# A change to a kernel

A Trainium2 kernel in Tile. Each change is traced through the code before it is run; then its result is given, and at the end why.

## The inputs

From the reference program:

~~~python
D_MODEL = 1024
BATCH = 1
SEQ = 512
DEPTH = 1
A_HEADS = 4
A_HEAD_DIM = 128
IDX_HEADS = 8
IDX_DIM = 64
TOPK_MAX = 256
B_HEADS = 4
B_KEY_DIM = 128
B_VAL_DIM = 128
B_CHUNK = 64
C_HEADS = 4
C_Q_RANK = 384
C_KV_RANK = 256
C_NOPE = 128
C_ROPE = 64
C_V = 128
ROPE_THETA = 10000.0
REL_BUCKETS = 32
REL_MAX_DIST = 128
D_FF = -(-8 * D_MODEL // (3 * 256)) * 256
QBLOCK = 128
EPS = 1e-6
N_BRANCH = 3
NEG_BIG = -1e30
LB_FLOOR = 1e-30
A_WIDTH = A_HEADS * A_HEAD_DIM
B_WIDTH = B_HEADS * B_VAL_DIM
C_WIDTH = C_HEADS * C_V
IN_SPLITS = (A_HEADS * A_HEAD_DIM, A_HEAD_DIM, A_HEAD_DIM,
             IDX_HEADS * IDX_DIM, IDX_DIM, IDX_HEADS,
             B_HEADS * B_KEY_DIM, B_HEADS * B_KEY_DIM,
             B_HEADS * B_VAL_DIM, B_HEADS * B_VAL_DIM,
             C_Q_RANK, C_KV_RANK, C_ROPE,
             N_BRANCH * D_MODEL)
IN_COLS = sum(IN_SPLITS)
kernel_name = 'hybrid_dsa_hgrn2_mla_block'
_drawn_inputs = setup_inputs
def setup_inputs(seed: int = 0) -> dict:
    key = jax.random.key(seed)
    ks = jax.random.split(key, 24)
    f32 = jnp.float32
    res_scale = (2 * DEPTH) ** -0.5
    def dense(k, shape, fan_in, scale=1.0):
        return jax.random.normal(k, shape, f32) * (scale * fan_in ** -0.5)
    def gain(k, shape):
        return 1.0 + 0.02 * jax.random.normal(k, shape, f32)
    x = jax.random.normal(ks[0], (BATCH, SEQ, D_MODEL), f32)
    offset = jax.random.randint(ks[1], (BATCH, 1), 0, 4096, dtype=jnp.int32)
    positions = offset + jnp.arange(SEQ, dtype=jnp.int32)[None, :]
    return {
        'x': x,
        'positions': positions,
        'w_in': dense(ks[2], (DEPTH, D_MODEL, IN_COLS), D_MODEL),
        'w_up_a': dense(ks[3], (DEPTH, A_WIDTH, D_MODEL), A_WIDTH),
        'w_up_b': dense(ks[4], (DEPTH, B_WIDTH, D_MODEL), B_WIDTH),
        'w_up_c': dense(ks[5], (DEPTH, C_WIDTH, D_MODEL), C_WIDTH),
        'w_out': dense(ks[6], (DEPTH, D_MODEL, D_MODEL), D_MODEL, res_scale),
        'mla_q_norm': gain(ks[7], (DEPTH, C_Q_RANK)),
        'mla_w_qb': dense(ks[8], (DEPTH, C_Q_RANK, C_HEADS * (C_NOPE + C_ROPE)), C_Q_RANK),
        'mla_kv_norm': gain(ks[9], (DEPTH, C_KV_RANK)),
        'mla_w_kvb': dense(ks[10], (DEPTH, C_KV_RANK, C_HEADS * (C_NOPE + C_V)), C_KV_RANK),
        'hgrn_lb_logits': 0.5 * jax.random.normal(ks[11], (DEPTH, B_HEADS * B_KEY_DIM), f32),
        'hgrn_out_norm': gain(ks[12], (DEPTH, B_VAL_DIM)),
        'rel_bias': 0.5 * jax.random.normal(ks[13], (REL_BUCKETS, A_HEADS), f32),
        'attn_norm': gain(ks[14], (DEPTH, D_MODEL)),
        'ffn_norm': gain(ks[15], (DEPTH, D_MODEL)),
        'w_ffn_gate': dense(ks[16], (DEPTH, D_MODEL, D_FF), D_MODEL),
        'w_ffn_up': dense(ks[17], (DEPTH, D_MODEL, D_FF), D_MODEL),
        'w_ffn_down': dense(ks[18], (DEPTH, D_FF, D_MODEL), D_FF, res_scale),
        'final_norm': gain(ks[19], (D_MODEL,)),
    }
def setup_inputs(seed=0):
    import zlib
    import numpy as np
    out = dict(_drawn_inputs(seed))
    spreads = {}
    factors = {'mla_q_norm': 8.0,
     'mla_kv_norm': 8.0,
     'hgrn_out_norm': 8.0,
     'attn_norm': 4.17,
     'ffn_norm': 5.267,
     'final_norm': 8.049,
     'rel_bias': 2.987}
    for name, (base, spread) in spreads.items():
        noise = np.random.default_rng([zlib.crc32(name.encode()), seed]).standard_normal(out[name].shape)
        drawn = base * np.exp(spread * noise) if base else spread * noise
        out[name] = __import__('jax').numpy.asarray(drawn.astype(out[name].dtype))
    for name, factor in factors.items():
        out[name] = (out[name] * factor).astype(out[name].dtype)
    return out
~~~

## The kernel

This version passes the check below. Parts that the changes do not touch are left out, as marked.

~~~python
from contextlib import ExitStack
import numpy as np
import concourse.bass as bass
import concourse.tile as tile
from concourse import mybir
from concourse._compat import with_exitstack
F32 = mybir.dt.float32
F32R = mybir.dt.float32r
I32 = mybir.dt.int32
I8 = mybir.dt.int8
BF16 = mybir.dt.bfloat16
AF = mybir.ActivationFunctionType
ALU = mybir.AluOpType
PSUM = bass.MemoryType.PSUM
T = 512
NT = 4
D = 1024
NF = 22
NG = 37
WARM = 11
PLAIN = (0, 1, 2, 13)
SLACK = 500.0
EPS = 1e-6
NEG = -1e30
GONE = -3e38
INV_FREQ = ['0x1.0000000000000p+0', '0x1.7ff2220000000p-1', '0x1.1feb340000000p-1', '0x1.afd1360000000p-2',
# ... lines 27 to 30 left out
            '0x1.9e7c6e0000000p-9', '0x1.36d21a0000000p-9', '0x1.d22a500000000p-10', '0x1.5d931c0000000p-10',
            '0x1.0624de0000000p-10', '0x1.8929180000000p-11', '0x1.26d42c0000000p-11', '0x1.ba2e4c0000000p-12',
            '0x1.4b96be0000000p-12', '0x1.f150280000000p-13', '0x1.74eea60000000p-13', '0x1.17a8e40000000p-13']
TWO_PI = (6.28125, 0.0019378662109375, -2.559031372584286e-06)
INV_TWO_PI = 0.15915494309189535
ROUND = 12582912.0
LOG_STEP = 7.694373607635498
LOG_SCALE = 0.0625 * float(np.exp(-0.504 / LOG_STEP))
PI_F = 3.1415925
C_AQ, C_AK, C_AV, C_IQ, C_IK, C_BQ, C_BF, C_BI, C_BG, C_CQ, C_CKV, C_KPE, C_G = (
    0, 512, 640, 768, 1280, 1352, 1864, 2376, 2888, 3400, 3784, 4040, 4104)
def _consts():
    f = np.zeros((128, 512 + 32), np.float32)
    p = np.arange(128)
    f[:, 384:512] = np.where(p[None, :] <= p[:, None], 0.0, NEG)
    f[:, 512:544] = np.array([float.fromhex(v) for v in INV_FREQ], np.float32)[None, :]
    lv = np.zeros((128, 5, 16), np.int32)
    q = np.arange(32)
    for n in range(5):
        h = 1 << n
        s, t = p[:, None] % 32, q[q % (2 * h) >= h][None, :]
        lv[:, n] = (s // (2 * h) == t // (2 * h)) & (s % (2 * h) < h)
    return f, lv.reshape(128, 80)
class Buf:
    def __init__(self, plan, cls, shape, dt, name):
        self.cls, self.shape, self.dt = cls, tuple(shape), dt
        self.slot, self.real, self.left, self.free_at, self.log = None, None, 0, 0.0, []
        plan.count += 1
        self.name = f"{name}_{plan.count}"
class View:
    def __init__(self, buf, idx, steps=()):
        self.buf, self.idx, self.steps = buf, idx, steps
    @property
    def shape(self):
        return (128,) + self.idx.shape
    def __getitem__(self, key):
        key = key if isinstance(key, tuple) else (key,)
        return View(self.buf, self.idx[key[1:]], self.steps + (lambda a: a[key],))
    def rearrange(self, pattern, **sizes):
        left, right = (p.strip() for p in pattern.split("->"))
        def groups(side):
            out, depth = [], None
            for w in side.replace("(", " ( ").replace(")", " ) ").split()[1:]:
                if w == "(":
                    depth = []
                elif w == ")":
                    out.append(depth)
                    depth = None
                elif depth is not None:
                    depth.append(w)
                else:
                    out.append([w])
            return out
        known = dict(sizes)
        for grp, n in zip(groups(left), self.idx.shape):
            for w in grp:
                if w in known:
                    n //= known[w]
            for w in grp:
                known.setdefault(w, n)
        atoms = [w for grp in groups(left) for w in grp]
        order = [atoms.index(w) for grp in groups(right) for w in grp]
        idx = self.idx.reshape([known[w] for w in atoms]).transpose(order)
        idx = idx.reshape([int(np.prod([known[w] for w in grp])) for grp in groups(right)])
        return View(self.buf, idx, self.steps + (lambda a: a.rearrange(pattern, **sizes),))
    def part(self, a, b):
        return View(self.buf, self.idx, self.steps + (lambda v: v[a:b],))
    def bitcast(self, dt):
        return View(self.buf, self.idx, self.steps + (lambda a: a.bitcast(dt),))
    def to_broadcast(self, shape):
        return View(self.buf, np.broadcast_to(self.idx, shape[1:]), self.steps + (lambda a: a.to_broadcast(shape),))
    def real(self):
        b = self.buf
        if b.real is None:
            pool, tag = b.slot
            b.real = pool.tile([128, *b.shape], b.dt, tag=tag, name=b.name)
        a = b.real
        for s in self.steps:
            a = s(a)
        return a
class Op:
    __slots__ = ("choices", "prio", "deps", "users", "ready", "bufs", "start", "end", "engine", "late")
TABLES = (AF.Exp, AF.Ln, AF.Sigmoid, AF.Silu, AF.Sin)
class Plan:
    LIMIT = {"sw": 18, "sf": 5, "fs": 8, "mm": 4, "up": 2, "ot": 2, "s": 3, "t": 3, "wh": 2, "wl": 2, "whx": 1, "wlx": 1,
             "sm": 5, "pT": 5, "mux": 5, "dist": 1, "bucket": 1, "bits": 1, "ah": 5, "al": 5}
    def __init__(self, slots):
        self.slots, self.ops, self.shift, self.count, self.gate = slots, [], 0, 0, None
    def tile(self, cls, shape, dt=F32, name="", tag=None):
        b = Buf(self, cls, shape, dt, name)
        b.tag = tag or cls
        return View(b, np.arange(int(np.prod(shape))).reshape(shape))
    def engine(self, name):
        plan = self
        class E:
            def __getattr__(self, method):
                return lambda *a, **k: plan.add([(name, method, a, k)])
        return E()
    def add(self, choices):
        op = Op()
        op.choices, op.prio = choices, self.shift + len(self.ops)
        op.deps, op.users, op.ready, op.bufs, op.late = set(), [], 0.0, [], 0
        _, method, a, k = choices[0]
        args = list(a) + list(k.values())
        outs = [k[n] for n in ("out", "accum_out") if n in k]
        if "out" not in k:
            outs.append(a[0])
        for v in args:
            if not isinstance(v, View):
                continue
            write = any(v is o for o in outs)
            b = v.buf
            mask = 0
            for i in np.unique(v.idx // 64) if b.cls != "bank" else (0,):
                mask |= 1 << int(i)
            keep = []
            for other, m, w in b.log:
                if m & mask and (write or w) and other is not op:
                    op.deps.add(other)
                if not (write and m | mask == mask):
                    keep.append((other, m, w))
            keep.append((op, mask, write))
            b.log = keep
            if b not in op.bufs:
                op.bufs.append(b)
                b.left += 1
        if self.gate:
            op.deps.add(self.gate)
        for d in op.deps:
            d.users.append(op)
        op.late = len(op.deps)
        self.ops.append(op)
        return op
    @staticmethod
    def cost(engine, method, a, k):
# ... lines 166 to 171 left out
        if engine == "PE":
            rhs = a[2]
            n = rhs.idx.size
            if method == "transpose":
                return 109.0
            if rhs.buf.dt == F32R:
                return n / 2.4 + 3 if n >= 256 else n * 4 / 2.4
            return n * 4 / 2.4
        if engine == "ACT":
            return n / 1.2 + (52 if psum else 93) + 93 * sum(isinstance(k.get(x), View) for x in ("scale", "bias")) + (92 if "accum_out" in k else 0)
        if engine == "DVE":
            if method == "reciprocal":
                return n * 8 / 0.96 + 68
            one = method in ("tensor_copy", "tensor_scalar") and not psum
            return n / (1.92 if one else 0.96) + 68 + (60 if method == "scalar_tensor_tensor" else 0)
        if method == "tensor_tensor" and k.get("op") == ALU.pow:
            return 165.0 * n + 300
        if method == "tensor_scalar":
            return n * 2.5 + 176 if k["op0"] in (ALU.is_le, ALU.is_equal, ALU.is_ge) else n * 0.832 + 162
        return n * 2.105 + 147
    def run(self):
        LAT = {"PE": 190.0, "SP": 0.0}
        engines = ("PE", "DVE", "ACT", "Pool", "SP")
        clock = {e: 0.0 for e in engines}
        avail = {e: [] for e in engines}
        dma, table = 0.0, None
        for op in self.ops:
            if not op.late:
                for c in op.choices:
                    avail[c[0]].append(op)
        order = []
        free = {c: [(0.0, s) for s in v] for c, v in self.slots.items()}
        held = {}
        left = len(self.ops)
        queue = sorted((o for o in self.ops if o.choices[0][0] == "SP"), key=lambda o: o.prio)
        def room(op):
            t = 0.0
            for b in op.bufs:
                if b.slot is None:
                    if not free[b.cls] or held.get(b.tag, 0) >= self.LIMIT.get(b.tag, 99):
                        return None
                    t = max(t, min(f for f, _ in free[b.cls]))
            return t
        while left:
            best = None
            for e in engines:
                tf = clock[e]
                opts = []
                for op in avail[e] if e != "SP" else queue[0:1]:
                    if op.late:
                        continue
                    r = room(op)
                    if r is not None:
                        opts.append((max(tf, op.ready, r), op.prio, op))
                if not opts:
                    continue
                o = min(opts, key=lambda o: o[:2])
                if best is None or o[0] < best[0]:
                    best = (o[0], e, o[2])
# ... lines 231 to 241 left out
            if e == "ACT" and len(c[2]) > 2 and c[2][2] in TABLES and c[2][2] != table:
                table = c[2][2]
                dur += 1280.0
            if e == "SP":
                queue.pop(0)
                clock[e] = start + 460.0
                dma = max(dma, start + 1100.0) + dur
                end = dma + 910.0
            else:
# ... lines 251 to 253 left out
                avail[x[0]].remove(op)
            for b in op.bufs:
                if b.slot is None:
                    i = min(range(len(free[b.cls])), key=lambda i: free[b.cls][i][0])
                    b.slot = free[b.cls].pop(i)[1]
                    held[b.tag] = held.get(b.tag, 0) + 1
                b.left -= 1
                b.free_at = max(b.free_at, end + LAT.get(e, 130.0))
                if not b.left:
                    free[b.cls].append((b.free_at, b.slot))
                    held[b.tag] -= 1
            for u in op.users:
                same = any(x[0] == e for x in u.choices)
                u.ready = max(u.ready, end + (0.0 if same and e == "PE" else LAT.get(e, 130.0)) + (
                    SLACK if not same and u.choices[0][0] == "PE" else 0.0))
                u.late -= 1
                if not u.late:
                    for x in u.choices:
                        avail[x[0]].append(u)
            order.append((op, c))
            left -= 1
        return order
    def emit(self, nc):
        real = {"PE": nc.tensor, "DVE": nc.vector, "ACT": nc.scalar, "Pool": nc.gpsimd, "SP": nc.sync}
        fix = lambda v: v.real() if isinstance(v, View) else v
        for op, (e, method, a, k) in self.run():
            getattr(real[e], method)(*[fix(v) for v in a], **{n: fix(v) for n, v in k.items()})
@with_exitstack
def block_kernel(ctx: ExitStack, tc: tile.TileContext, x, positions, w_in, w_up_a, w_up_b, w_up_c, w_out, mla_q_norm,
                 mla_w_qb, mla_kv_norm, mla_w_kvb, hgrn_lb_logits, hgrn_out_norm, rel_bias, attn_norm, ffn_norm,
                 w_ffn_gate, w_ffn_up, w_ffn_down, final_norm, consts_f, consts_i, out):
    nc = tc.nc
    slots = {}
    for cls, n in (("st", 24), ("raw", 3), ("big", 10), ("hT", 2), ("g", NG), ("bank", 8)):
        pool = ctx.enter_context(tc.tile_pool(name="p_" + cls, bufs=1, **(dict(space=PSUM) if cls == "bank" else {})))
        slots[cls] = [(pool, f"{cls}{i}") for i in range(n)]
    cpool = ctx.enter_context(tc.tile_pool(name="cpool", bufs=1))
    plan = Plan(slots)
    V, A, P, PE, SP = (plan.engine(e) for e in ("DVE", "ACT", "Pool", "PE", "SP"))
    names = [0]
    def nm(s):
        names[0] += 1
        return f"{s}{names[0]}"
    def g(shape=(128, 512), dt=F32, name="g"):
        return plan.tile("g", shape[1:], dt, name)
    def o8(dt=F32R, name="o8"):
        return plan.tile("big", (4, 512), dt, name, tag="o8")
    def st(n=1, name="st"):
        return plan.tile("st", (n,), F32, name)
    def const(shape, dt=F32, name="c"):
        v = plan.tile(nm("const"), shape, dt, name)
        slots[v.buf.cls] = [(cpool, v.buf.cls)]
        v.buf.left = 1
        return v
    def bank(tag, shape=(128, 512)):
        return plan.tile("bank", shape[1:], F32, "ps", tag=tag)
    f32 = lambda ap: ap.bitcast(F32)
    def bcast(ap_1d, n):
        return bass.AP(tensor=ap_1d.tensor, offset=ap_1d.offset, ap=[[0, 128], [1, n]])
    xt = []
    def load_x(t):
        xa = g(name="xa")
        xb = g(name="xb")
        SP.dma_start(xa, x[0, t * 128:(t + 1) * 128, 0:512])
        SP.dma_start(xb, x[0, t * 128:(t + 1) * 128, 512:1024])
        xt.append((xa, xb))
    ident = const((128,), F32, "ident")
    P.memset(ident, 0.0)
    P.affine_select(out=ident, in_=ident, compare_op=ALU.not_equal, fill=1.0, base=0, pattern=[[-1, 128]],
                    channel_multiplier=1)
    warm = bank("t")
    for _ in range(WARM):
        PE.matmul(warm[:, 0:128], ident, ident, start=True, stop=True)
    mhalf = const((8,), F32, "mhalf")
    P.memset(mhalf, -0.5)
    load_x(0)
    gn = (g(name="gna"), g(name="gnb"))
    for i in range(2):
        SP.dma_start(gn[i], bcast(attn_norm[0, i * 512:(i + 1) * 512], 512))
    class W:
        pass
    def unit(segs, kt, width, tag=""):
        w = W()
        w.kt = kt
        w.hi = plan.tile("big", (kt, width), F32R, "whi", tag="wh" + tag)
        w.lo = plan.tile("big", (kt, width), F32R, "wlo", tag="wl" + tag)
        kk = max(1, min(kt, 1024 // width))
        while kt % kk:
            kk -= 1
        for k0 in range(0, kt, kk):
            n = min(kk, kt - k0)
            raw = plan.tile("raw", (n, width), F32, "raw")
            for src, c0 in segs:
                cols = src.shape[-1] if len(src.shape) == 2 else src.shape[-1] * src.shape[-2]
                s = src[k0 * 128:(k0 + n) * 128]
                if len(src.shape) == 2:
                    SP.dma_start(raw[:, :, c0:c0 + cols], s.rearrange("(k p) c -> p k c", p=128))
                else:
                    for k in range(n):
                        SP.dma_start(
                            raw[:, k, c0:c0 + cols].rearrange("p (a b) -> p a b", b=src.shape[-1]),
                            s[k * 128:(k + 1) * 128])
            A.copy(w.hi[:, k0:k0 + n], raw)
            V.tensor_sub(w.lo[:, k0:k0 + n], raw, f32(w.hi[:, k0:k0 + n]))
        return w
    def mm3(o, lh, ll, rh, rl, first, last):
        PE.matmul(o, lh, rh, start=first, stop=False)
        PE.matmul(o, lh, rl, start=False, stop=False)
        PE.matmul(o, ll, rh, start=False, stop=last)
    def colsA(o, w, c0, h, kt, tt=slice(0, 512)):
        for k in range(kt):
            mm3(o[:, tt], w.hi[:, k, c0:c0 + 128], w.lo[:, k, c0:c0 + 128], h[0][:, k, tt], h[1][:, k, tt], k == 0,
                k == kt - 1)
    def rowsB(o, h, t, w, c0, n, kt, k0=0, first=True, last=True):
        tt = slice(t * 128, (t + 1) * 128)
        for k in range(kt):
            mm3(o, h[0][:, k0 + k, tt], h[1][:, k0 + k, tt], w.hi[:, k, c0:c0 + n], w.lo[:, k, c0:c0 + n],
                first and k == 0, last and k == kt - 1)
    def rstd(m, n, name="r"):
        r = st(n, name)
        P.tensor_tensor(r, m, mhalf[:, 0:n], op=ALU.pow)
        return r
    def rms2(ss, name):
        m = st(1, "ms")
        V.scalar_tensor_tensor(m, ss[:, 0:1], EPS, ss[:, 1:2], op0=ALU.add, op1=ALU.add)
        return rstd(m, 1, name)
    def rms(ss, n, name):
        m = st(n, "ms")
        V.tensor_scalar(m, ss, EPS, None, op0=ALU.add)
        return rstd(m, n, name)
    def split_ps(hi_ap, lo_ap, pst):
        A.copy(hi_ap, pst)
        V.tensor_sub(lo_ap, pst, f32(hi_ap))
    hT = (plan.tile("hT", (8, 512), F32R, "hT_hi"), plan.tile("hT", (8, 512), F32R, "hT_lo"))
# ... lines 388 to 405 left out
    def src(c0, n):
        return wi[:, c0:c0 + n]
# ... lines 408 to 414 left out
    def rows_group(segs, width, put):
        pst = [bank("mm") for _ in range(NT)]
        nk = min(8, 2048 // width)
        while 8 % nk:
            nk -= 1
        for k0 in range(0, 8, nk):
            w = unit([(s[k0 * 128:(k0 + nk) * 128], c) for s, c in segs], nk, width)
            for t in range(NT):
                rowsB(pst[t][:, :width], hT, t, w, 0, width, nk, k0=k0, first=k0 == 0, last=k0 + nk == 8)
        for t in range(NT):
            put(t, pst[t])
    ikh = g(dt=F32R, name="ikh")
    ikl = (g(dt=F32R, name="ike"), g(dt=F32R, name="iko"))
    def two_parts(hi, los, pt, tt):
        A.copy(hi[:, tt], pt)
        for e, lo in enumerate(los):
            a, b = (0, 64) if e == 0 else (64, 128)
            V.tensor_sub(lo[:, tt].part(a, b), pt.part(a, b), f32(hi[:, tt]).part(a, b))
    def zeros(los):
        for e, lo in enumerate(los):
            for c in range(0, 512, 256):
                A.copy(lo[:, c:c + 256].part(*((64, 128), (0, 64))[e]), cm[:, 0:256].part(*((64, 128), (0, 64))[e]))
    def put1(t, p):
        A.copy(va[:, t], p[:, 0:128])
        ikz = g((128, 2, 64), name="ikz")
        for e in range(2):
            A.copy(ikz[:, e], p[:, 128:192])
        A.copy(iw[:, t], p[:, 192:200])
        A.copy(kpn[:, t], p[:, 200:264])
        pt = bank("t", (128, 128))
        PE.transpose(pt, ikz.rearrange("p a b -> p (a b)"), ident)
        two_parts(ikh, ikl, pt, slice(t * 128, (t + 1) * 128))
    def put4(t, p):
        cq[t] = g((128, 384), name="cq")
        A.copy(cq[t], p[:, 0:384])
    def put3(t, p):
        ckk[t] = g((128, 256), name="ckk")
        A.copy(ckk[t], p[:, 0:256])
    cqp = [bank("mm") for _ in range(NT)]
    wcq = []
    def cq_half(e):
        wcq.append(unit([(src(C_CQ, 384)[512 * e:512 * e + 512], 0)], 4, 384))
    def cq_mm(t, e):
        rowsB(cqp[t][:, :384], hT, t, wcq[e], 0, 384, 4, k0=4 * e, first=e == 0, last=e == 1)
# ... lines 459 to 481 left out
    SP.dma_start(invf, consts_f[:, 512:544])
    ci = const((5, 16), I8, "ci")
    cw = g((128, 5, 16), I32, "cw")
    SP.dma_start(cw.rearrange("p a b -> p (a b)"), consts_i)
    A.copy(ci, cw)
    id32 = const((1, 32), F32, "id32")
    for i in range(4):
        A.copy(id32[:, 0].part(32 * i, 32 * i + 32), ident[:, 32 * i:32 * i + 32].part(32 * i, 32 * i + 32))
    pos_i = const((4,), I32, "pos_i")
    SP.dma_start(pos_i, positions[0].rearrange("(a p) -> p a", p=128))
    posr_i = g(dt=I32, name="posr_i")
    SP.dma_start(posr_i, bass.AP(tensor=positions.tensor, offset=positions.offset, ap=[[0, 128], [1, 512]]))
    rb = const((32, 4), F32, "rb")
    SP.dma_start(rb.rearrange("p b h -> p (b h)"),
                 bass.AP(tensor=rel_bias.tensor, offset=rel_bias.offset, ap=[[0, 128], [1, 128]]))
    lbl = const((4,), F32, "lbl")
    SP.dma_start(lbl, hgrn_lb_logits[0].rearrange("(a p) -> p a", p=128))
    hgn = const((1,), F32, "hgn")
    SP.dma_start(hgn, hgrn_out_norm[0].rearrange("(p a) -> p a", a=1))
    qng = g((128, 384), name="qng")
    SP.dma_start(qng, bcast(mla_q_norm[0], 384))
    kvg = g((128, 256), name="kvg")
    SP.dma_start(kvg, bcast(mla_kv_norm[0], 256))
    zeros(ikl)
    rows_group([(src(C_AV, 128), 0), (src(C_IK, 72), 128), (src(C_KPE, 64), 200)], 264, put1)
    pos_f = const((4,), F32, "pos_f")
    V.tensor_copy(pos_f, pos_i)
    posr = g(name="posr")
    V.tensor_copy(posr, posr_i)
    sncs = g((128, 2, 4, 32), name="sncs")
    sn, cs = sncs[:, 0], sncs[:, 1]
    ang = g((128, 4, 32), name="ang")
    for t in range(NT):
        V.tensor_scalar(ang[:, t], invf, pos_f[:, t:t + 1], None, op0=ALU.mult)
    kk_ = g((128, 4, 32), name="kk")
    V.tensor_scalar(kk_, ang, INV_TWO_PI, ROUND, op0=ALU.mult, op1=ALU.add)
    V.tensor_scalar(kk_, kk_, ROUND, None, op0=ALU.subtract)
    for c in TWO_PI:
        V.scalar_tensor_tensor(ang, kk_, -c, ang, op0=ALU.mult, op1=ALU.add)
    V.tensor_scalar(ang, ang, PI_F, -PI_F, op0=ALU.min, op1=ALU.max)
    A.activation(sn, ang, AF.Sin)
    A.activation(cs, ang, AF.Sin, scale=0.5)
    V.tensor_mul(cs, cs, cs)
    V.tensor_scalar(cs, cs, -2.0, 1.0, op0=ALU.mult, op1=ALU.add)
    lbe = const((4,), F32, "lbe")
    V.tensor_sub(lbe, lbl, lbl)
    A.activation(lbe, lbe, AF.Exp)
    lbr = const((4,), F32, "lbr")
    V.reciprocal(lbr, lbe)
    V.tensor_mul(lbe, lbe, lbr)
    lb = const((4,), F32, "lb")
    V.tensor_sub(lb, lbe, lbe)
    lbm = const((4,), F32, "lbm")
    V.tensor_scalar(lbm, lb, 1e-30, None, op0=ALU.max)
    om = const((4,), F32, "om")
    V.tensor_scalar(om, lb, -1.0, 1.0, op0=ALU.mult, op1=ALU.add)
    rbd = const((16, 4), F32, "rbd")
    rb2 = rb.rearrange("p (k two) h -> p k two h", two=2)
    V.tensor_sub(rbd, rb2[:, :, 1], rb2[:, :, 0])
    cqT = (o8(name="cqT_hi"), o8(name="cqT_lo"))
    ckT = (o8(name="ckT_hi"), o8(name="ckT_lo"))
    kph = g(dt=F32R, name="kph")
    kpl = (g(dt=F32R, name="kpe"), g(dt=F32R, name="kpo"))
    zeros(kpl)
    def rope(dst, a, heads, t):
        c = cs[:, t:t + 1].to_broadcast([128, heads, 32]) if heads > 1 else cs[:, t:t + 1]
        s = sn[:, t:t + 1].to_broadcast([128, heads, 32]) if heads > 1 else sn[:, t:t + 1]
        tmp = g((128, heads, 64), name="rt")
        V.tensor_mul(dst[:, :, 0:32], a[:, :, 0:32], c)
        V.tensor_mul(tmp[:, :, 0:32], a[:, :, 32:64], s)
        V.tensor_mul(dst[:, :, 32:64], a[:, :, 32:64], c)
        V.tensor_mul(tmp[:, :, 32:64], a[:, :, 0:32], s)
        V.tensor_sub(dst[:, :, 0:32], dst[:, :, 0:32], tmp[:, :, 0:32])
        V.tensor_add(dst[:, :, 32:64], dst[:, :, 32:64], tmp[:, :, 32:64])
# ... lines 556 to 593 left out
    IDX_SCALE = float(np.float32((64 ** -0.5) * (8 ** -0.5)))
    for i in range(1, NT):
        S = 128 * (i + 1)
        sc = g(name="score")
        score[i] = sc
        for h in range(8):
            p = bank("s")
            q = iqT[h][:, i * 128:(i + 1) * 128]
            PE.matmul(p[:, :S], q, ikh[:, :S], start=True, stop=False)
            PE.matmul(p[:, :S], q, ikl[h % 2][:, :S], start=False, stop=True)
            rl = g(name="rl")
            A.activation(rl[:, :S], p[:, :S], AF.Relu)
            if h == 0:
                V.tensor_scalar(sc[:, :S], rl[:, :S], iw[:, i, 0:1], None, op0=ALU.mult)
            else:
                V.scalar_tensor_tensor(sc[:, :S], rl[:, :S], iw[:, i, h:h + 1], sc[:, :S], op0=ALU.mult, op1=ALU.add)
        V.scalar_tensor_tensor(sc[:, :S], sc[:, :S], IDX_SCALE, cm[:, 512 - S:512], op0=ALU.mult, op1=ALU.add)
    def topk_round(i):
        S = 128 * (i + 1)
        m8 = st(8, "m8")
        V.max(m8, score[i][:, :S])
        V.match_replace(score[i][:, :S], m8, score[i][:, :S], GONE)
    bias = {}
    def bias_unit(parts, heads):
        n = sum(128 * (i + 1) for i, _ in parts)
        d = plan.tile("g", (512,), F32, "dist", tag="dist")[:, :n]
        for i, c in parts:
            V.tensor_scalar(d[:, c:c + 128 * (i + 1)], posr[:, 0:128 * (i + 1)], -1.0, pos_f[:, i:i + 1], op0=ALU.mult,
                            op1=ALU.add)
        b = plan.tile("g", (512,), F32, "bucket", tag="bucket")[:, :n]
        V.tensor_scalar(b, d, 16.0, LOG_SCALE, op0=ALU.max, op1=ALU.mult)
        A.activation(b, b, AF.Ln)
        V.tensor_scalar(b, b, LOG_STEP, ROUND, op0=ALU.mult, op1=ALU.add)
        V.tensor_scalar(b, b, ROUND, 0.0, op0=ALU.subtract, op1=ALU.max)
        V.tensor_scalar(d, d, 0.0, 16.0, op0=ALU.max, op1=ALU.min)
        V.scalar_tensor_tensor(b, b, 15.0, d, op0=ALU.min, op1=ALU.add)
        bits = plan.tile("g", (4, 512), I8, "bits", tag="bits")
        for k in (4, 3, 2, 1):
            V.tensor_scalar(bits[:, k - 1, :n], b, float(1 << k), None, op0=ALU.is_ge)
            V.scalar_tensor_tensor(b, bits[:, k - 1, :n], -float(1 << k), b, op0=ALU.mult, op1=ALU.add)
        per = 512 // n
        for h0 in range(0, 4, per):
            stack = []
            for k in range(16):
                leaf = plan.tile("g", (per, n), F32, "mux", tag="mux" if k else "g")
                for e in range(per):
                    dk, tk = rbd[:, k, h0 + e:h0 + e + 1], rb[:, 2 * k, h0 + e:h0 + e + 1]
                    plan.add([("ACT", "activation", (leaf[:, e], b, AF.Identity), dict(scale=dk, bias=tk)),
                              ("DVE", "tensor_scalar", (leaf[:, e], b, dk, tk), dict(op0=ALU.mult, op1=ALU.add))])
                stack.append(leaf)
                lev = 0
                while k >> lev & 1:
                    top = stack.pop()
                    m = bits[:, lev:lev + 1, :n]
                    V.copy_predicated(stack[-1], m.to_broadcast([128, per, n]) if per > 1 else m, top)
                    lev += 1
            for e in range(per):
                for i, c in parts:
                    bias[h0 + e, i] = stack[0][:, e, c:c + 128 * (i + 1)]
    def block_mask(i):
        S = 128 * (i + 1)
        if i == 0:
            n = cm[:, 384:512]
        else:
            n = g(name="neg")[:, :S]
            V.tensor_scalar(n, score[i][:, :S], -2e38, NEG, op0=ALU.is_gt, op1=ALU.mult)
        for h in range(4):
            V.tensor_add(bias[h, i], bias[h, i], n)
    plan.shift += 1000000
    for i in range(1, NT):
        for _ in range(16):
            topk_round(i)
    plan.shift -= 1000000
    def background(fn, *a):
        plan.shift += 1000000
        plan.gate = plan.ops[-1]
        fn(*a)
        plan.gate = None
        plan.shift -= 1000000
    background(bias_unit, [(3, 0)], range(4))
    SC_C = float(np.float32(192 ** -0.5))
    wq = mla_w_qb[0].rearrange("k (h c) -> k h c", c=192)
    wk = mla_w_kvb[0].rearrange("k (h c) -> k h c", c=256)
    w = unit([(wq[:, :, 0:128], 0)], 3, 512)
    qnT = []
    for h in range(4):
        p = bank("mm")
        colsA(p, w, 128 * h, cqT, 3)
        q = g(name="qnT")
        A.activation(q, p, AF.Copy, scale=SC_C)
        qnT.append(q)
    w = unit([(wk[:, :, 0:128], 0)], 2, 512)
    knT = []
# ... lines 687 to 719 left out
    def soft(p, i, addend=None):
        S = 128 * (i + 1)
        s = plan.tile("g", (512,), F32, "sm", tag="sm")
# ... lines 723 to 738 left out
        pT = plan.tile("g", (512,), F32, "pT", tag="pT")
        A.copy(pT[:, :S], pt[:, :S])
        return pT
    def attend(h, logits, addend, value, dst):
        ot = bank("ot")
        for i in range(NT):
            S = 128 * (i + 1)
            p = bank("s")
            logits(p, i, S)
            pT = soft(p, i, addend(i, S))
            for j in range(i + 1):
                PE.matmul(ot[:, i * 128:(i + 1) * 128], value(j), pT[:, j * 128:(j + 1) * 128], start=j == 0,
                          stop=j == i)
        split_ps(dst[0][:, h], dst[1][:, h], ot)
    background(bias_unit, [(2, 0), (0, 384)], range(4))
    ocT = (o8(name="oc_hi"), o8(name="oc_lo"))
    def c_logits(h):
        def f(p, i, S):
            tt = slice(i * 128, (i + 1) * 128)
            n = max(S, 256)
            PE.matmul(p[:, :n], qpT[:, h, tt], kph[:, :n], start=True, stop=False)
            PE.matmul(p[:, :n], qpT[:, h, tt], kpl[h % 2][:, :n], start=False, stop=False)
            PE.matmul(p[:, :S], qnT[h][:, tt], knT[h][:, :S], start=False, stop=True)
        return f
    for h in range(4):
        attend(h, c_logits(h), lambda i, S: cm[:, 512 - S:512], lambda j, h=h: vc[j][:, h * 128:(h + 1) * 128], ocT)
    fT, kT, qT = {}, {}, {}
    def b_f(h, p):
        fT[h] = g(name="fT")
        kT[h] = g(name="kT")
        A.activation(fT[h], p, AF.Sigmoid)
        A.activation(kT[h], p, AF.Sigmoid, scale=-1.0)
        V.tensor_scalar(fT[h], fT[h], om[:, h:h + 1], lbm[:, h:h + 1], op0=ALU.mult, op1=ALU.add)
        V.tensor_scalar(kT[h], kT[h], om[:, h:h + 1], None, op0=ALU.mult)
    def b_q(h, p):
        qT[h] = g(name="qT")
        A.activation(qT[h], p, AF.Copy, scale=float(np.float32(128 ** -0.5)))
    def put2(t, p):
        bi[t] = g(name="bi")
        A.copy(bi[t], p)
    def put5(t, p):
        bgt[t] = g(name="bgt")
        A.activation(bgt[t], p, AF.Silu)
    background(bias_unit, [(1, 0)], range(4))
    rows_group([(src(C_BI, 512), 0)], 512, put2)
    rows_group([(src(C_BG, 512), 0)], 512, put5)
    obT = (o8(name="ob_hi"), o8(name="ob_lo"))
    def hgrn_pair(hs):
        qp, at, ac, tt_ = {}, {}, {}, {}
        for h in hs:
# ... lines 789 to 792 left out
            for c in range(4):
                for i in range(4):
                    m = 128 * c + 32 * i
                    PE.matmul(pd[:, c].part(32 * i, 32 * i + 32), kT[h][:, m:m + 32], qT[h][:, m:m + 32], start=True,
                              stop=True)
            V.tensor_mul(ac[h], pd, id32.to_broadcast([128, 4, 32]))
# ... lines 799 to 852 left out
        for h in hs:
# ... lines 854 to 883 left out
            pf = pt.rearrange("p a b -> p (a b)")
            A.activation(obT[0][:, h], pf, AF.Copy, scale=hgn)
            V.scalar_tensor_tensor(obT[1][:, h], pf, hgn, f32(obT[0][:, h]), op0=ALU.mult, op1=ALU.subtract)
    for pr in range(2):
        w = unit([(src(C_BF + 256 * pr, 256), 0)], 8, 256)
# ... lines 889 to 892 left out
        w = unit([(src(C_BQ + 256 * pr, 256), 0)], 8, 256)
        for c in range(2):
            p = bank("mm")
            colsA(p, w, 128 * c, hT, 8)
            b_q(2 * pr + c, p)
        hgrn_pair((2 * pr, 2 * pr + 1))
    aqT = []
    for u in range(2):
        w = unit([(src(C_AQ + 256 * u, 256), 0)], 8, 256)
        for c in range(2):
            p = bank("mm")
            colsA(p, w, 128 * c, hT, 8)
            q = g(name="aqT")
            A.activation(q, p, AF.Copy, scale=float(np.float32(128 ** -0.5)))
            aqT.append(q)
    w = unit([(src(C_AK, 128), 0)], 8, 128)
    p = bank("mm")
# ... lines 910 to 912 left out
    mixed = [None] * 8
    def branch(n, wu, o, first):
        wuu = None
        for u in range(4):
# ... lines 917 to 938 left out
    def a_logits(h):
        def f(p, i, S):
            PE.matmul(p[:, :S], aqT[h][:, i * 128:(i + 1) * 128], akT[:, :S], start=True, stop=True)
        return f
    for h in range(4):
        attend(h, a_logits(h), lambda i, S, h=h: bias[h, i], lambda j: va[:, j], oaT)
# ... lines 945 to 951 left out
    def acc8(hi_of, lo_of, wsrc, nk, tail):
        us = nk // 2
        held = []
        for u in range(us):
            w = unit([(wsrc[u * 256:(u + 1) * 256], 0)], 2, 1024)
            if u >= us - tail:
                held.append((u, w))
                continue
            for t in range(NT):
                for half in range(2):
                    yield_mm(t, half, [(u, w)], u == 0, False, hi_of, lo_of)
        return held
    def yield_mm(t, half, lst, first, last, hi_of, lo_of):
        tt = slice(t * 128, (t + 1) * 128)
        cc = slice(half * 512, (half + 1) * 512)
        for n, (u, w) in enumerate(lst):
            for k in range(2):
                kk = 2 * u + k
                mm3(banks[half][t], hi_of(kk)[:, tt], lo_of(kk)[:, tt], w.hi[:, k, cc], w.lo[:, k, cc],
                    first and n == 0 and k == 0, last and n == len(lst) - 1 and k == 1)
    mh = lambda k: mx[k // 4][0][:, k % 4]
    ml = lambda k: mx[k // 4][1][:, k % 4]
    held = acc8(mh, ml, w_out[0], 8, 2)
# ... lines 975 to 977 left out
    h2 = (plan.tile("hT", (8, 512), F32R, "h2_hi"), plan.tile("hT", (8, 512), F32R, "h2_lo"))
    hf = [plan.tile("big", (8, 256), F32, "hf", tag="o8") for _ in range(2)]
# ... lines 980 to 990 left out
    ff = {}
    def ffn_mm(f, parts):
        if f not in ff:
            w = unit([(w_ffn_gate[0][:, f * 128:(f + 1) * 128], 0), (w_ffn_up[0][:, f * 128:(f + 1) * 128], 128)], 8, 256,
                     "x" if f < 2 else "")
            ff[f] = (w, bank("mm"), bank("mm"))
        w, p1, p2 = ff[f]
        for tt in parts:
            colsA(p1, w, 0, h2, 8, tt)
            colsA(p2, w, 128, h2, 8, tt)
# ... lines 1001 to 1003 left out
    def sums():
        y = [[hf[t][:, 4 * k:4 * k + 4] for t in range(2)] for k in range(2)]
        t12 = plan.tile("big", (2, 4, 256), F32, "t12", tag="o8")
        t34 = plan.tile("big", (2, 4, 256), F32, "t34", tag="o8")
# ... lines 1008 to 1012 left out
        for n, tf in enumerate((t12, t34)):
            hi = plan.tile("big", (2, 4, 256), F32R, "th", tag="o8")
            lo = plan.tile("big", (2, 4, 256), F32R, "tl", tag="o8")
# ... lines 1016 to 1020 left out
    def block(k, t):
        return h2[0][:, k, t], h2[1][:, k, t]
    def ffn_seven(wsrc, f, tsum):
        t1, t2, t3, t4 = tsum
        x = []
        for e in range(2):
            raw = plan.tile("raw", (4, 256), F32, "raw")
            SP.dma_start(raw, wsrc[0][512 * e:512 * e + 512, f * 128:f * 128 + 256].rearrange("(k p) c -> p k c", p=128))
            x.append([raw[:, :, 0:128], raw[:, :, 128:256]])
        def two(v):
            hi = plan.tile("g", (4, 128), F32R, "sh", tag="sw")
            lo = plan.tile("g", (4, 128), F32R, "sl", tag="sw")
            A.copy(hi, v)
            V.tensor_sub(lo, v, f32(hi))
            return hi, lo
        def add(method, a, b):
            o = plan.tile("g", (4, 128), F32, "sf", tag="sf")
            getattr(V, method)(o, a, b)
            return o
        def prod(o, wt, h):
            for k in range(4):
                mm3(o, wt[0][:, k], wt[1][:, k], h[0][:, k], h[1][:, k], k == 0, k == 3)
# ... lines 1043 to 1084 left out
        parts = (a[:, 0:256], a[:, 256:512], b[:, 0:256], b[:, 256:512])
# ... lines 1086 to 1097 left out
    def a_part(k, e):
        if k not in ahl:
            hi = plan.tile("g", (512,), F32R, "ah", tag="ah")
            lo = plan.tile("g", (512,), F32R, "al", tag="al")
            A.copy(hi, act[k])
            V.tensor_sub(lo, act[k], f32(hi))
            ahl[k] = (hi, lo)
        return ahl[k][e]
    banks = [[bank("mm") for _ in range(NT)], [bank("s"), bank("s"), bank("t"), bank("t")]]
    ah = lambda k: a_part(k, 0)
    al = lambda k: a_part(k, 1)
    held = acc8(ah, al, w_ffn_down[0], NF, 2)
# ... lines 1110 to 1136 left out
_INS = ['x', 'positions', 'w_in', 'w_up_a', 'w_up_b', 'w_up_c', 'w_out', 'mla_q_norm', 'mla_w_qb', 'mla_kv_norm',
        'mla_w_kvb', 'hgrn_lb_logits', 'hgrn_out_norm', 'rel_bias', 'attn_norm', 'ffn_norm', 'w_ffn_gate', 'w_ffn_up',
        'w_ffn_down', 'final_norm']
def kernel(**inputs):
# ... lines 1141 to 1143 left out
    arrays, args = {}, []
    given = [(n, np.ascontiguousarray(inputs[n])) for n in _INS] + list(zip(("consts_f", "consts_i"), _consts()))
    for name, a in given:
        arrays[f"in_{name}"] = a
        args.append(nc.dram_tensor(f"in_{name}", a.shape, mybir.dt.from_np(a.dtype), kind="ExternalInput").ap())
    args.append(nc.dram_tensor("out_0", (1, T, D), F32, kind="ExternalOutput").ap())
# ... lines 1150 to 1154 left out
~~~

## The check

Each version is built for the chip and then run in the instruction-level simulator with its race detector on. The run must end, and the outputs must be finite and agree with the reference within bounds. A version can fail by a data race, a semaphore race, a deadlock, NaN or inf, wrong values, a read of memory that it has not written, or a refusal by the build. The simulator fills memory that was never written with NaN and refuses most reads of bytes that still belong to an earlier tile. Tile gives a tile its slot at its first write; tiles of one tag take their slots in the order in which the code first writes them, while other ready work may be reordered; a deadlock over slots is found when the kernel is built. The race detector takes semaphore waits and drains, with what follows from them, as order. Queue order serves between TensorE's matmuls and transposes, except in the row-tile case below; on another engine it does not order a compute instruction's write after an earlier compute instruction's read, whatever the distance. It also counts as data races, when nothing orders them, two engines on one PSUM bank and 32-partition quadrant, reads included; two matmuls from different row tiles of one tiling mode into one bank and quadrant; and two Pool instructions in which different Q7 cores both read or both write the same 16 partitions, the cores being counted from each operand's start partition. A wait on an engine's compute instruction covers its earlier compute instructions. Most reads of SBUF or PSUM bytes last written under another tensor's name are refused, padding included.

## Change 1, to the kernel above

~~~diff
--- before.py
+++ after.py
@@ -34,16 +34,19 @@
 TWO_PI = (6.28125, 0.0019378662109375, -2.559031372584286e-06)
 INV_TWO_PI = 0.15915494309189535
 ROUND = 12582912.0
-LOG_STEP = 7.694373607635498
-LOG_SCALE = 0.0625 * float(np.exp(-0.504 / LOG_STEP))
+BOUNDS = tuple(range(1, 17)) + tuple(int(np.ceil(16 * 8 ** (k / 16))) for k in range(1, 16))
+TL = 640
 PI_F = 3.1415925
 C_AQ, C_AK, C_AV, C_IQ, C_IK, C_BQ, C_BF, C_BI, C_BG, C_CQ, C_CKV, C_KPE, C_G = (
     0, 512, 640, 768, 1280, 1352, 1864, 2376, 2888, 3400, 3784, 4040, 4104)
 def _consts():
-    f = np.zeros((128, 512 + 32), np.float32)
+    f = np.zeros((128, 512 + 32 + TL), np.float32)
     p = np.arange(128)
     f[:, 384:512] = np.where(p[None, :] <= p[:, None], 0.0, NEG)
     f[:, 512:544] = np.array([float.fromhex(v) for v in INV_FREQ], np.float32)[None, :]
+    d = 511 - np.arange(TL)
+    f[:32, 544:] = p[:32, None] == np.sum(d[None, :] >= np.array(BOUNDS)[:, None], 0)[None, :]
+    f[32, 544:1056] = np.arange(512)
     lv = np.zeros((128, 5, 16), np.int32)
     q = np.arange(32)
     for n in range(5):
@@ -113,7 +116,7 @@
 TABLES = (AF.Exp, AF.Ln, AF.Sigmoid, AF.Silu, AF.Sin)
 class Plan:
     LIMIT = {"sw": 18, "sf": 5, "fs": 8, "mm": 4, "up": 2, "ot": 2, "s": 3, "t": 3, "wh": 2, "wl": 2, "whx": 1, "wlx": 1,
-             "sm": 5, "pT": 5, "mux": 5, "dist": 1, "bucket": 1, "bits": 1, "ah": 5, "al": 5}
+             "sm": 5, "pT": 5, "ah": 5, "al": 5}
     def __init__(self, slots):
         self.slots, self.ops, self.shift, self.count, self.gate = slots, [], 0, 0, None
     def tile(self, cls, shape, dt=F32, name="", tag=None):
@@ -132,8 +135,9 @@
         op.deps, op.users, op.ready, op.bufs, op.late = set(), [], 0.0, [], 0
         _, method, a, k = choices[0]
         args = list(a) + list(k.values())
-        outs = [k[n] for n in ("out", "accum_out") if n in k]
-        if "out" not in k:
+        outs = [k[n] for n in ("out", "accum_out") if n in k] + k.get("outs", [])
+        args += k.get("outs", [])
+        if "out" not in k and "outs" not in k:
             outs.append(a[0])
         for v in args:
             if not isinstance(v, View):
@@ -184,6 +188,8 @@
                 return n * 8 / 0.96 + 68
             one = method in ("tensor_copy", "tensor_scalar") and not psum
             return n / (1.92 if one else 0.96) + 68 + (60 if method == "scalar_tensor_tensor" else 0)
+        if method == "branch":
+            return 1500.0
         if method == "tensor_tensor" and k.get("op") == ALU.pow:
             return 165.0 * n + 300
         if method == "tensor_scalar":
@@ -277,6 +283,9 @@
         real = {"PE": nc.tensor, "DVE": nc.vector, "ACT": nc.scalar, "Pool": nc.gpsimd, "SP": nc.sync}
         fix = lambda v: v.real() if isinstance(v, View) else v
         for op, (e, method, a, k) in self.run():
+            if method == "branch":
+                k["body"](nc, *[fix(v) for v in a], *[fix(v) for v in k["outs"]])
+                continue
             getattr(real[e], method)(*[fix(v) for v in a], **{n: fix(v) for n, v in k.items()})
 @with_exitstack
 def block_kernel(ctx: ExitStack, tc: tile.TileContext, x, positions, w_in, w_up_a, w_up_b, w_up_c, w_out, mla_q_norm,
@@ -324,6 +333,12 @@
     warm = bank("t")
     for _ in range(WARM):
         PE.matmul(warm[:, 0:128], ident, ident, start=True, stop=True)
+    dpool = ctx.enter_context(tc.tile_pool(name="dpool", bufs=1, space=bass.MemoryType.DRAM))
+    def dram(n, name):
+        v = plan.tile(nm("dram"), (n,), F32, name)
+        slots[v.buf.cls] = [(dpool, v.buf.cls)]
+        v.buf.left = 1
+        return v
     mhalf = const((8,), F32, "mhalf")
     P.memset(mhalf, -0.5)
     load_x(0)
@@ -494,6 +509,22 @@
     rb = const((32, 4), F32, "rb")
     SP.dma_start(rb.rearrange("p b h -> p (b h)"),
                  bass.AP(tensor=rel_bias.tensor, offset=rel_bias.offset, ap=[[0, 128], [1, 128]]))
+    rbk = const((4,), F32, "rbk")
+    SP.dma_start(rbk.part(0, 32), rel_bias)
+    oh = (g(name="oh"), g((128, 128), name="oh"))
+    tb = (g(name="tb"), g((128, 128), name="tb"))
+    table, skew = dram(TL, "table"), dram(4 * TL, "skew")
+    for n, (a, b) in enumerate(((0, 512), (512, TL))):
+        SP.dma_start(oh[n].part(0, 32), consts_f[0:32, 544 + a:544 + b])
+        p = bank("t")[:, 0:b - a].part(0, 4)
+        PE.matmul(p, rbk.part(0, 32), oh[n].part(0, 32), start=True, stop=True)
+        A.copy(tb[n].part(0, 4), p)
+        SP.dma_start(table[:, a:b].part(0, 4), tb[n].part(0, 4))
+    SP.dma_start(skew, View(table.buf, table.idx, (
+        lambda a: bass.AP(tensor=a.tensor, offset=a.offset, ap=[[0, 128], [1, 4 * TL]]),)))
+    line = g(name="line")
+    SP.dma_start(line, bass.AP(tensor=consts_f.tensor, offset=consts_f.offset + 32 * consts_f.shape[1] + 544,
+                               ap=[[0, 128], [1, 512]]))
     lbl = const((4,), F32, "lbl")
     SP.dma_start(lbl, hgrn_lb_logits[0].rearrange("(a p) -> p a", p=128))
     hgn = const((1,), F32, "hgn")
@@ -508,6 +539,12 @@
     V.tensor_copy(pos_f, pos_i)
     posr = g(name="posr")
     V.tensor_copy(posr, posr_i)
+    ext = [const((1,), F32, "ext") for _ in range(2)]
+    odd = const((1,), I32, "odd")
+    jkp = g(name="jkp")
+    for e, u, v in ((ext[0], posr, line), (ext[1], line, posr)):
+        V.tensor_tensor_reduce(out=jkp, in0=u, in1=v, scale=1.0, scalar=-3e38, op0=ALU.subtract, op1=ALU.max, accum_out=e)
+    V.scalar_tensor_tensor(odd, ext[0], -1.0, ext[1], op0=ALU.mult, op1=ALU.not_equal)
     sncs = g((128, 2, 4, 32), name="sncs")
     sn, cs = sncs[:, 0], sncs[:, 1]
     ang = g((128, 4, 32), name="ang")
@@ -535,9 +572,6 @@
     V.tensor_scalar(lbm, lb, 1e-30, None, op0=ALU.max)
     om = const((4,), F32, "om")
     V.tensor_scalar(om, lb, -1.0, 1.0, op0=ALU.mult, op1=ALU.add)
-    rbd = const((16, 4), F32, "rbd")
-    rb2 = rb.rearrange("p (k two) h -> p k two h", two=2)
-    V.tensor_sub(rbd, rb2[:, :, 1], rb2[:, :, 0])
     cqT = (o8(name="cqT_hi"), o8(name="cqT_lo"))
     ckT = (o8(name="ckT_hi"), o8(name="ckT_lo"))
     kph = g(dt=F32R, name="kph")
@@ -614,42 +648,43 @@
         V.max(m8, score[i][:, :S])
         V.match_replace(score[i][:, :S], m8, score[i][:, :S], GONE)
     bias = {}
-    def bias_unit(parts, heads):
-        n = sum(128 * (i + 1) for i, _ in parts)
-        d = plan.tile("g", (512,), F32, "dist", tag="dist")[:, :n]
-        for i, c in parts:
-            V.tensor_scalar(d[:, c:c + 128 * (i + 1)], posr[:, 0:128 * (i + 1)], -1.0, pos_f[:, i:i + 1], op0=ALU.mult,
-                            op1=ALU.add)
-        b = plan.tile("g", (512,), F32, "bucket", tag="bucket")[:, :n]
-        V.tensor_scalar(b, d, 16.0, LOG_SCALE, op0=ALU.max, op1=ALU.mult)
-        A.activation(b, b, AF.Ln)
-        V.tensor_scalar(b, b, LOG_STEP, ROUND, op0=ALU.mult, op1=ALU.add)
-        V.tensor_scalar(b, b, ROUND, 0.0, op0=ALU.subtract, op1=ALU.max)
-        V.tensor_scalar(d, d, 0.0, 16.0, op0=ALU.max, op1=ALU.min)
-        V.scalar_tensor_tensor(b, b, 15.0, d, op0=ALU.min, op1=ALU.add)
-        bits = plan.tile("g", (4, 512), I8, "bits", tag="bits")
-        for k in (4, 3, 2, 1):
-            V.tensor_scalar(bits[:, k - 1, :n], b, float(1 << k), None, op0=ALU.is_ge)
-            V.scalar_tensor_tensor(b, bits[:, k - 1, :n], -float(1 << k), b, op0=ALU.mult, op1=ALU.add)
-        per = 512 // n
-        for h0 in range(0, 4, per):
-            stack = []
-            for k in range(16):
-                leaf = plan.tile("g", (per, n), F32, "mux", tag="mux" if k else "g")
-                for e in range(per):
-                    dk, tk = rbd[:, k, h0 + e:h0 + e + 1], rb[:, 2 * k, h0 + e:h0 + e + 1]
-                    plan.add([("ACT", "activation", (leaf[:, e], b, AF.Identity), dict(scale=dk, bias=tk)),
-                              ("DVE", "tensor_scalar", (leaf[:, e], b, dk, tk), dict(op0=ALU.mult, op1=ALU.add))])
-                stack.append(leaf)
-                lev = 0
-                while k >> lev & 1:
-                    top = stack.pop()
-                    m = bits[:, lev:lev + 1, :n]
-                    V.copy_predicated(stack[-1], m.to_broadcast([128, per, n]) if per > 1 else m, top)
-                    lev += 1
-            for e in range(per):
-                for i, c in parts:
-                    bias[h0 + e, i] = stack[0][:, e, c:c + 128 * (i + 1)]
+    def load_bias():
+        b3 = [g(name="bias3") for _ in range(4)]
+        b20 = [g(name="bias2") for _ in range(4)]
+        b1 = [g((128, 2, 256), name="bias1") for _ in range(2)]
+        for h in range(4):
+            bias[h, 3], bias[h, 2], bias[h, 0] = b3[h], b20[h][:, 0:384], b20[h][:, 384:512]
+            bias[h, 1] = b1[h // 2][:, h % 2]
+        keys = [(h, i) for i in (3, 2, 1, 0) for h in range(4)]
+        for h, i in keys:
+            S = 128 * (i + 1)
+            first = TL * h + 511 - 128 * i
+            SP.dma_start(bias[h, i], View(skew.buf, np.arange(S), (
+                lambda a, first=first, S=S: bass.AP(tensor=a.tensor, offset=a.offset + first,
+                                                    ap=[[4 * TL - 1, 128], [1, S]]),)))
+        scr = [g(name="scr") for _ in range(4)]
+        def general(nc, odd, posr, pos_f, rb, *tiles):
+            q = nc.gpsimd
+            r = q.value_load(odd[0:1, 0:1])
+            with tc.If(r != 0):
+                for i in range(NT):
+                    S = 128 * (i + 1)
+                    d, w, e, u = (v[:, :S] for v in tiles[:4])
+                    q.tensor_scalar(d, posr[:, :S], -1.0, pos_f[:, i:i + 1], op0=ALU.mult, op1=ALU.add)
+                    bh = [t for t, k in zip(tiles[4:], keys) if k[1] == i]
+                    for h in range(4):
+                        q.tensor_scalar(bh[h], d, 1.0, rb[:, 0, h:h + 1], op0=ALU.is_lt, op1=ALU.mult)
+                    q.tensor_scalar(w, d, float(BOUNDS[0]), None, op0=ALU.is_ge)
+                    for k in range(1, 32):
+                        if k < 31:
+                            q.tensor_scalar(e, d, float(BOUNDS[k]), None, op0=ALU.is_ge)
+                            q.tensor_tensor(w, w, e, op=ALU.subtract)
+                        for h in range(4):
+                            q.tensor_scalar(u, w, rb[:, k, h:h + 1], None, op0=ALU.mult)
+                            q.tensor_tensor(bh[h], bh[h], u, op=ALU.add)
+                        w, e = e, w
+        plan.add([("Pool", "branch", (odd, posr, pos_f, rb), dict(
+            body=general, outs=scr + [bias[k] for k in keys]))])
     def block_mask(i):
         S = 128 * (i + 1)
         if i == 0:
@@ -670,7 +705,6 @@
         fn(*a)
         plan.gate = None
         plan.shift -= 1000000
-    background(bias_unit, [(3, 0)], range(4))
     SC_C = float(np.float32(192 ** -0.5))
     wq = mla_w_qb[0].rearrange("k (h c) -> k h c", c=192)
     wk = mla_w_kvb[0].rearrange("k (h c) -> k h c", c=256)
@@ -750,7 +784,6 @@
                 PE.matmul(ot[:, i * 128:(i + 1) * 128], value(j), pT[:, j * 128:(j + 1) * 128], start=j == 0,
                           stop=j == i)
         split_ps(dst[0][:, h], dst[1][:, h], ot)
-    background(bias_unit, [(2, 0), (0, 384)], range(4))
     ocT = (o8(name="oc_hi"), o8(name="oc_lo"))
     def c_logits(h):
         def f(p, i, S):
@@ -779,7 +812,6 @@
     def put5(t, p):
         bgt[t] = g(name="bgt")
         A.activation(bgt[t], p, AF.Silu)
-    background(bias_unit, [(1, 0)], range(4))
     rows_group([(src(C_BI, 512), 0)], 512, put2)
     rows_group([(src(C_BG, 512), 0)], 512, put5)
     obT = (o8(name="ob_hi"), o8(name="ob_lo"))
@@ -896,6 +928,7 @@
             colsA(p, w, 128 * c, hT, 8)
             b_q(2 * pr + c, p)
         hgrn_pair((2 * pr, 2 * pr + 1))
+    load_bias()
     aqT = []
     for u in range(2):
         w = unit([(src(C_AQ + 256 * u, 256), 0)], 8, 256)
~~~

### Trace

1. The hunks, in order.
- Constants: `BOUNDS` (31 thresholds) and `TL = 640` replace the log constants.
- `_consts`: `f` grows to 1184 columns; rows 0..31 of columns 544: hold a one-hot bucket table, row 32 holds `arange(512)`.
- `LIMIT`: tags `mux`, `dist`, `bucket`, `bits` go.
- `Plan.add`, `cost`, `emit`: a new `outs` list and a `branch` method.
- `dpool` and `dram`: DRAM tiles, one tag each.
- After `rb`: `rbk`, `oh`, `tb`, `line`, two banks of tag `t`, DRAM `table` [128, 640] and `skew` [128, 2560].
- After `posr`: `ext`, `jkp`, int32 `odd`, three VectorE instructions.
- `rbd` is removed.
- `bias_unit` becomes `load_bias`: ten bias tiles, 16 DMAs, four `scr` tiles, one `tc.If` on GpSimd.
- Three `background(bias_unit, ...)` calls go; `load_bias()` follows the last `hgrn_pair`.

2. Do the buckets match the old code? Old, for d above 16: b = min(d, 16) + min(15, round(7.694·ln(d/16) − 0.504)), and 7.694 = 16/ln 8. New thresholds are ceil(16·8^(k/16)): 19, 21, 24, 27, 31, 35, 40, 46, 52, 59, 67, 77, 87, 99, 113.
- d = 18: old 0.906 − 0.504 rounds to 0, bucket 16; new count 16.
- d = 19: 1.322 − 0.504 rounds to 1, bucket 17; new 17.
- d = 46: 8.126 − 0.504 rounds to 8, bucket 24; new 16 + 8.
- d = 113: 15.04 − 0.504 rounds to 15, bucket 31; new 31.
- Negative d counts no threshold: bucket 0, as `max(d, 0)` gave.

3. The table matmul. `rbk.part(0, 32)` is [32, 4], `oh[n].part(0, 32)` is [32, 512] then [32, 128]; all reads stay in the 32 partitions the DMAs wrote. The output is [4, 512] fp32, one bank, then [4, 128], with `start=True, stop=True`. Both start at partition 0, so one row tile. `A.copy(tb[n].part(0, 4), p)` reads only the four written partitions. Result: table[h, j] = rel_bias[bucket(511 − j), h].

4. Does the `skew` DMA read unwritten DRAM? Its source is `ap=[[0, 128], [1, 4 * TL]]`, elements 0..2559 of `table`. With rows of 640 elements these are rows 0..3, filled by `table[:, 0:512].part(0, 4)` and `table[:, 512:640].part(0, 4)`. The repeat is on the source; the Trainium skill, "DMA: Bandwidth & Descriptors", allows a repeating source and forbids only a repeating destination. The same page warns that a queue does not order two DMAs, so the order must be a semaphore. The hand-built AP keeps `tensor=a.tensor`, the tile's own tensor, which is what the dependency tracking has to go on. In the plan, `View(table.buf, table.idx, ...)` overlaps both writes, so it is emitted after them.

5. The skewed reads. Element (p, s) lies at `first + 2559·p + s`, which is row p, column 640h + 511 − 128i − p + s. Inside head h the index is j = 511 − (128i + p − s), so d = query − key.
- i = 0, h = 0: j runs from 384 (p = 127, s = 0) to 638 (p = 0, s = 127).
- i = 1: p = 127, s = 0 gives 256; the top is 383 + 255 = 638.
- i = 3, h = 3: `first` = 2047; p = 127, s = 0 gives j = 0; the last address is 2047 + 324993 + 511 = 327551, under 327680.

No read leaves its head's 640 columns. The partition-crossing step sits on the DRAM side; the SBUF sides are plain slices. The plan mask from `np.arange(S)` understates the columns, but the single writer of `skew` covers every mask bit, so the dependency is recorded.

6. The flag. `line` starts at 32·1184 + 544 and reads `arange(512)`. With positions = offset + s, `ext[0]` = max(posr − line) = offset and `ext[1]` = −offset, exact in fp32 below 4608. `odd` = (−offset != −offset) = 0; for offset 0 the compare is −0.0 against 0.0, equal as floats. The two reduces both write `jkp`, a write after a write on VectorE, and `odd` reads `ext` directly after; both go through tiles, for which Tile emits the waits. All operands are SBUF, start at partition 0, and `odd` is a 4-byte write. `scalar=-3e38` is finite. The Trainium skill does not say how `tensor_tensor_reduce` is built; it appears nowhere in the printed passing code, so its acceptance stays an open risk.

7. The branch. `q.value_load(odd[0:1, 0:1])` reads a tile written by VectorE; with r = 0 the body is skipped and the DMA values stand. The body still has to build: GpSimd only, SBUF only, about 4·(6 + 31·8 + 60) = 1256 instructions, every operand on partitions 0..127, so each Q7 core keeps its own 16. Who first writes `scr`? Only the body: `d`, then `w`, `e`, `u`, each written before it is read. On the skipped path nothing touches them, so nothing reads them unwritten. Their slots are handed out at a write inside the conditional block, and later tiles reuse those tags. How Tile releases them across a skipped block is builder behaviour that the Trainium skill does not say. Readers of `bias` after the block depend on both the DMA and the conditional write.

8. Slots of class `g`, `NG = 37`. `posr` now lives until the branch, through all of `hgrn_pair`; before, it lived to the last `bias_unit`. In exchange `dist`, `bucket`, `bits` and five `mux` no longer occupy slots during that phase. At the branch: ten bias, four `scr`, `posr`, three `score`, plus `aqT` work, about 22 from the printed lines. Does `room` give four distinct slots? It tests only that `free[b.cls]` is non-empty, while the branch pops four; with fewer than four free, `min` over an empty range would raise at build. The SP queue is taken as `queue[0:1]` in priority order, so the bias DMAs come after the last `C_BQ` unit and can start while pair 1 of `hgrn_pair` holds its tiles. That count rests on `hgrn_pair` and `run`, partly left out. Pool runs the `rstd` of `hgrn_pair` at earlier priority; none of it depends on the branch, so no cycle shows.

9. Removed code. `rbd` has no other printed reader. Removing the `Ln` activation and `copy_predicated` calls takes no needed wait from other work, since Tile derives the waits anew from the accesses. `block_mask` reads `bias[h, i]` with shapes 128, 256, 384, 512 as before; its call is left out, in the lines following `branch`. `cost` opens with lines left out and now meets DMAs on DRAM views and the `branch` arguments. SBUF growth is a few small constants against the removed `rbd`.

10. Weighing. Values, bounds and written-before-read all close on the printed lines, and no fault is certain on any schedule. The possible ones, in the order met: a build refusal at `tensor_tensor_reduce`, `value_load` or the four-slot pop; then trouble over `scr` slots around the skipped block; then a DRAM race. The riskiest new access is the skewed read of `skew`, closed by `ap=[[4 * TL - 1, 128], [1, S]]` with `first = TL * h + 511 - 128 * i`, which stays within written bytes of the tile. The forecast is a pass, with moderate confidence.

Verdict before the run: it passes the check (chance of passing: 57 in 100).

### Result

The version deadlocked.

~~~text
DeadlockException: Deadlock detected!
Tile scr_689_2465 (needed by I-2477, InstTensorScalarPtr from kernel.py::683) is waiting for a slot of tag 'g1' of pool 'p_g' (bufs=1); all of that tag's slots are held by posr_130_325.
If the tiles on a line above must be live at the same time, raise bufs= for their tag or give some of them another tag.
  line 1183, in kernel: with tile.TileContext(nc) as tc:
~~~

## Trying a fix

The message says that `scr_689_2465`, written by `q.tensor_scalar(u, w, rb[:, k, h:h + 1], ...)` at line 683, waits for slot `g1`, which `posr_130_325` holds. `run` walks `op.bufs` in order: the branch is the last user of `posr`, so `b.left` reaches 0 and `g1` returns to `free`; the `scr` tiles behind it then take slots. The first three drained the older free ones, and `u` got `g1`. Yet the body reads `posr` again at i = 1, 2, 3, after `u` is first written. `room` checked for one slot, not four. The change's one-op branch with four new tiles sets this off. A repair must take slots before any release, count them, and fit the three free ones: `posr` itself can serve as `d`, without more SBUF.

~~~diff
--- before.py
+++ after.py
@@ -215,5 +215,6 @@
             for b in op.bufs:
                 if b.slot is None:
-                    if not free[b.cls] or held.get(b.tag, 0) >= self.LIMIT.get(b.tag, 99):
+                    need = sum(x.slot is None and x.cls == b.cls for x in op.bufs)
+                    if len(free[b.cls]) < need or held.get(b.tag, 0) >= self.LIMIT.get(b.tag, 99):
                         return None
                     t = max(t, min(f for f, _ in free[b.cls]))
@@ -264,4 +265,5 @@
                     b.slot = free[b.cls].pop(i)[1]
                     held[b.tag] = held.get(b.tag, 0) + 1
+            for b in op.bufs:
                 b.left -= 1
                 b.free_at = max(b.free_at, end + LAT.get(e, 130.0))
@@ -663,6 +665,6 @@
                 lambda a, first=first, S=S: bass.AP(tensor=a.tensor, offset=a.offset + first,
                                                     ap=[[4 * TL - 1, 128], [1, S]]),)))
-        scr = [g(name="scr") for _ in range(4)]
-        def general(nc, odd, posr, pos_f, rb, *tiles):
+        scr = [g(name="scr") for _ in range(3)]
+        def general(nc, odd, pos_f, rb, *tiles):
             q = nc.gpsimd
             r = q.value_load(odd[0:1, 0:1])
@@ -671,5 +673,5 @@
                     S = 128 * (i + 1)
                     d, w, e, u = (v[:, :S] for v in tiles[:4])
-                    q.tensor_scalar(d, posr[:, :S], -1.0, pos_f[:, i:i + 1], op0=ALU.mult, op1=ALU.add)
+                    q.tensor_scalar(d, d, -1.0, pos_f[:, i:i + 1], op0=ALU.mult, op1=ALU.add)
                     bh = [t for t, k in zip(tiles[4:], keys) if k[1] == i]
                     for h in range(4):
@@ -684,6 +686,7 @@
                             q.tensor_tensor(bh[h], bh[h], u, op=ALU.add)
                         w, e = e, w
-        plan.add([("Pool", "branch", (odd, posr, pos_f, rb), dict(
-            body=general, outs=scr + [bias[k] for k in keys]))])
+                    q.tensor_scalar(d, d, -1.0, pos_f[:, i:i + 1], op0=ALU.mult, op1=ALU.add)
+        plan.add([("Pool", "branch", (odd, pos_f, rb), dict(
+            body=general, outs=[posr] + scr + [bias[k] for k in keys]))])
     def block_mask(i):
         S = 128 * (i + 1)
~~~

The branch now takes three new slots before it frees any, and the failed build had three to give, so the plan should keep its order up to there. `posr` becomes the distance in place; the second, identical `tensor_scalar` restores it exactly for integer positions. Ordinary operations already listed their output first, so their slots stay. What remains is what the deadlock hid: releases of `scr` around the skipped block, the register branch and the DRAM skew. A pass is somewhat likelier than not. Chance of passing: 62 in 100.

The patched version passed the check.

The run confirms that the deadlock is gone and that three scratch tiles fit. By the printed loop, releasing only after every pop removes the fault. The split, `room`'s count and the reuse of `posr` were not tested alone, and if exactly three older slots were free, as the message suggests, three `scr` tiles would have missed `g1` even under the old loop. With its count `room` could also have waited for a fourth slot, so the run does not show that a repair must fit the three. That ordinary operations list their output first does not cover `accum_out`, which `tensor_tensor_reduce` lists after its inputs; that slots elsewhere stay therefore rests partly on lines left out. The flag should skip the body on these inputs, so the body, its restore step included, was built but no value checked it. One scratch tile is given up. `room` still takes the earliest free time for several slots, which affects planned times. The patched version was not run on a chip.

## Why change 1 failed

Two tiles that are live together cannot share a tag with `bufs=1`: a planner may hand an input's slot to an output of the same op only if every use of that input precedes the output's first write and, where the input is written before an `If` and used inside it, only if that output is first written after the `If`. The rule, but for its clause on the `If`, follows from the message and the printed body. Before the change, an op was one instruction and mostly had its output as `a[0]`, which took its slot before any input was released.

On a chip. The build stops while the instructions are being ordered, so no program exists and nothing reaches a chip.

The trace in hindsight. Step 8 reached the loop and asked "Does `room` give four distinct slots?", but considered only `min` over an empty range. It took for granted that a popped slot was free of the op's own inputs, although it had noted "`posr` now lives until the branch". Its close, "no cycle shows", looked at Pool's `rstd` and not at the slots inside the block. Step 7 placed the `scr` risk in the release across a skipped block, which is not the cause; its count of 1256 instructions holds. Step 8's estimate of about 22 tiles looks too low: that `u` got `g1` after three older slots suggests that 34 of the 37 were taken before the `scr` tiles. Step 10's "no fault is certain on any schedule" is false, since the planned slots made the build fail.

The empty pop that steps 8 and 10 feared could not happen in the failing loop: each `scr`, used by the branch alone, went back into `free` right after its pop, so `min` always had an entry, and too few free slots led to sharing instead of an error. It becomes possible once the releases come after the pops, and in the patched version the count in `room` rules it out.

To carry over. When a planner treats a multi-instruction block as one op, run its allocate-and-free loop by hand in argument order, and check that an input at its last use cannot hand its slot to an output that the block first writes before it has finished with that input, or, where the input is written before an `If` and used inside it, to any output first written inside that `If`.
